# A change to a kernel

A Trainium2 kernel in raw Bass. Each change is traced through the code before it is run; then its result is given, and at the end why.

## The inputs

From the reference program:

~~~python
D_MODEL = 1024
BATCH = 1
SEQ = 512
DEPTH = 2
CTX_LEN = 256
GRID_W = 64
N_MOD = 9
ATTN_WIDTH = 512
CONV_WIDTH = 256
FOURIER_WIDTH = 256
MIX_WIDTH = ATTN_WIDTH + CONV_WIDTH + FOURIER_WIDTH
N_HEADS = 4
HEAD_DIM = 64
V_DIM = 2 * HEAD_DIM
QK_WIDTH = N_HEADS * 2 * HEAD_DIM
V_WIDTH = N_HEADS * V_DIM
ATTN_IN = 2 * QK_WIDTH + V_WIDTH
CONV_IN = 2 * CONV_WIDTH
IN_WIDTH = ATTN_IN + CONV_IN + FOURIER_WIDTH
CONV_K = 31
FOURIER_GROUPS = 4
FOURIER_GDIM = FOURIER_WIDTH // FOURIER_GROUPS
D_FF = 2816
ROPE_BASE = 10000.0
ROT_AXIS = HEAD_DIM // 2
Q_BLOCK = 128
EPS = 1e-6
kernel_name = "hybrid_diffattn_conformer_fnet_macaron_dit"
~~~

The reference program's inputs, by name, type and shape:

~~~text
x: float32 [1, 512, 1024]
c: float32 [1, 1024]
ctx: float32 [1, 256, 1024]
c_ctx: float32 [1024]
w_ada: float32 [2, 1024, 9216]
b_ada: float32 [2, 9216]
g_ffn1: float32 [2, 1024]
g_mix: float32 [2, 1024]
g_ffn2: float32 [2, 1024]
w_ffn1_gate: float32 [2, 1024, 2816]
w_ffn1_up: float32 [2, 1024, 2816]
w_ffn1_down: float32 [2, 2816, 1024]
w_ffn2_gate: float32 [2, 1024, 2816]
w_ffn2_up: float32 [2, 1024, 2816]
w_ffn2_down: float32 [2, 2816, 1024]
w_in: float32 [2, 1024, 2304]
lambda_q1: float32 [2, 64]
lambda_k1: float32 [2, 64]
lambda_q2: float32 [2, 64]
lambda_k2: float32 [2, 64]
g_subln: float32 [2, 128]
w_dw: float32 [2, 31, 256]
b_dw: float32 [2, 256]
g_conv_ln: float32 [2, 256]
b_conv_ln: float32 [2, 256]
w_pw: float32 [2, 256, 256]
b_pw: float32 [2, 256]
w_fourier: float32 [2, 256, 256]
b_fourier: float32 [2, 256]
w_out: float32 [2, 1024, 1024]
g_final: float32 [1024]
~~~

## The kernel

This version passes the check below. Parts that the changes do not touch are left out, as marked.

~~~python
import math
from contextlib import ExitStack
import numpy as np
import concourse.bass as bass
from concourse import mybir
DEPTH = 2
D = 1024
LAT, CTX = 512, 256
TOK = LAT + CTX
KD = D // 128
FF = 2816
GW = 256
NG = FF // GW
HEADS = 4
HD = 64
QKW = 512
CONVW = 256
TAPS = 31
# ... lines 19 to 22 left out
RING = 3
TILE = 2048
# ... lines 25 to 29 left out
ROW = {}
_at = 0
for _name, _n in (("b_ada", 72), ("g_ffn1", 8), ("g_mix", 8), ("g_ffn2", 8), ("g_subln", 1), ("b_dw", 2),
                  ("g_conv_ln", 2), ("b_conv_ln", 2), ("b_pw", 2), ("b_fourier", 2)):
    ROW[_name] = (_at, _n)
# ... lines 35 to 43 stand in the diff
    return ONLY_LAT if norm >= 5 else BOTH
PIECES = ((0, LAT, 0), (LAT, CTX, 1), (0, LAT // 2, 0), (LAT // 2, LAT // 2, 0))
def seg_order(q):
# ... lines 47 to 74 left out
class Plan:
# ... lines 76 to 82 left out
        self.split = {}
# ... lines 84 to 87 left out
    def slot(self, key, bank=None):
        if bank is None:
            bank = self.bank
            self.bank = (bank + 1) % 8
        self.slots[key] = (self.n, bank, self.uses[bank])
        self.n += 1
        self.uses[bank] += 1
    def tile(self, key, split=True):
        self.raw[key] = len(self.tiles)
        self.tiles.append(key)
        if split:
            self.split[key] = self.nsplit
            self.nsplit += 1
    def used(self, key, slot):
        self.lastuse[key] = slot
    def ada(self, blocks):
# ... lines 104 to 109 stand in the diff
                    self.slot(("stat", 0, s))
# ... lines 111 to 120 stand in the diff
            self.slot(("side", f, g), (self.bank + 4) % 8)
    def ffn(self, f):
        ns = len(segs_of((0, 2, 3, 5)[f]))
        after = (1, 3, 4, 6)[f]
# ... lines 125 to 144 left out
            self.tile(("G", f, 0))
# ... lines 146 to 149 left out
            self.tile(("G", f, g))
# ... lines 151 to 163 left out
    def mix(self, l):
# ... lines 165 to 229 left out
        for v, s in out_order(l):
# ... lines 231 to 234 left out
            self.used(("out", l, v), ("out", l, 2 * v + 1, s))
        self.slot(("stat", 3 * l + 2, seg_order(3 * l + 2)[1]))
    def build(self):
# ... lines 238 to 245 stand in the diff
            self.mix(l)
            self.ffn(2 * l + 1)
        for t in OUT_ORDER:
            for half in range(2):
                self.slot(("xout", t, half))
# ... lines 251 to 253 left out
def trunk(nc, a):
    F, R = mybir.dt.float32, mybir.dt.float32r
    ALU, ACT, AX = mybir.AluOpType, mybir.ActivationFunctionType, mybir.AxisListType
    plan = Plan()
    ctx = ExitStack()
    with ctx:
        used = [0]
        used[0] = (nc.sbuf_base + 31) // 32 * 32
        def at(name, shape, dt, offset):
            return nc.alloc_sbuf_tensor_at(name, shape, dt, offset=offset, align_bytes=4)
        def sb(name, shape, dt=F):
            t = at(name, shape, dt, used[0])
            used[0] += 4 * math.prod(shape[1:])
            return t
        xT = sb("xT", [128, KD, TOK])
        h_at = used[0]
        h_hi = sb("h_hi", [128, KD, TOK], R)
# ... lines 271 to 277 stand in the diff
        rope_c = sb("rope_c", [128, LAT])
# ... lines 279 to 285 stand in the diff
        gate = sb("gate", [128, DEPTH, 3, KD, 2])
        gsub = sb("gsub", [128, DEPTH])
        epsc = sb("epsc", [128, 1])
        neglam = sb("neglam", [128, DEPTH])
        nb = sb("nb", [128, 2, 2])
        sums = sb("sums", [128, 2, 2])
        rs = sb("rs", [128, 2, 2])
        M = (used[0] + 31) // 32 * 32
        S3 = 4 * TOK
        hid_hi = at("hid_hi", [128, 2, 2, TOK], R, M)
        hid_lo = at("hid_lo", [128, 2, 2, TOK], R, M + 4 * S3)
        sil = at("sil", [128, 2, TOK], F, M + 8 * S3)
        prod = at("prod", [128, 2, TOK], F, M + 10 * S3)
        sq = at("sq", [128, 2, TOK], F, M + 12 * S3)
        std = at("std", [128, TOK], F, M + 2 * S3)
        rstd = at("rstd", [128, TOK], F, M + 3 * S3)
        tn = at("tn", [128, 2, TOK], F, M + 6 * S3)
        sqsum = at("sqsum", [128, TOK], F, M + 8 * S3)
        cpad = at("cpad", [128, KD, 32], F, M + 9 * S3)
# ... lines 305 to 314 stand in the diff
        kT = at("kT", [128, HEADS, TOK], F, M)
        qT = at("qT", [128, HEADS, TOK], F, M + 4 * S3)
        vN = at("vN", [128, TOK // 128, QKW], F, M + 8 * S3)
        xN = at("xN", [128, TOK // 128, CONVW], F, M + 12 * S3)
        yline = at("yline", [128, 2, LINE], F, M + 14 * S3)
        acc_at = M + 14 * S3 + 4 * 2 * LINE
        acc = at("acc", [128, 2, LINE - 2 * HALF], F, (acc_at + 31) // 32 * 32)
# ... lines 322 to 333 left out
        ps = ctx.enter_context(nc.psum_tensor("ps", [128, 8, 512], F))
        pflat = ps[:].rearrange("p b n -> p (b n)")
        def sem(name):
            return ctx.enter_context(nc.semaphore(name))
        products = sem("products")
        bank_free = [sem(f"bank_free{b}") for b in range(8)]
# ... lines 340 to 346 stand in the diff
        ctx_landed = sem("ctx_landed")
        out_landed = [sem(f"out_landed{i}") for i in range(2)]
# ... lines 349 to 352 left out
        cpad_ready = sem("cpad_ready")
        side_landed = [sem(f"side_landed{i}") for i in range(2)]
        side_summed = sem("side_summed")
        side_done = sem("side_done")
# ... lines 357 to 382 left out
        lam_dot = sem("lam_dot")
        lam_exp = sem("lam_exp")
        pad_zeroed = sem("pad_zeroed")
        block = ctx.enter_context(nc.Block())
        def lin(value, key, g, it):
# ... lines 388 to 390 left out
            step = value(key(g + 2)) - v
# ... lines 392 to 396 left out
        def wait_products(eng, key, g=None, it=None):
            eng.wait_ge(products, number(key) if g is None else lin(number, key, g, it))
        def wait_bank(pe, key, g=None, it=None):
            k0 = key if g is None else key(g)
            use = plan.slots[k0][2]
            if use or it is not None:
                pe.wait_ge(bank_free[plan.slots[k0][1]], use if g is None else lin(lambda k: plan.slots[k][2], key, g, it))
        def wait_freed(eng, key, g=None, it=None):
            k0 = key if g is None else key(g)
            eng.wait_ge(bank_free[plan.slots[k0][1]], freed(key) if g is None else lin(freed, key, g, it))
        def bank_of(key):
            return plan.slots[key][1]
        def pt(key, n=512):
            return ps[:, plan.slots[key][1], 0:n]
        def raw_of(key):
            return raw[plan.raw[key] % RING]
        arrived, total = {}, [0] * RING
        for key in plan.tiles:
            total[plan.raw[key] % RING] += 16 * {"conv": 2, "W": 4}.get(key[0], 1)
            arrived[key] = total[plan.raw[key] % RING]
        def wait_landed(eng, key, g=None, it=None):
# ... lines 418 to 432 left out
        def side_number(key):
            return side_list.index(key)
        consts = []
        def load_sizes(key):
            dst = raw_of(key)
            k = key[0]
            if k == "ada":
                _, l, b, half = key
                return [(a["w_ada"][l, 512 * half:512 * half + 512, 512 * b:512 * b + 512]
                         .rearrange("(k p) n -> p k n", p=128), dst[:].rearrange("p (k n) -> p k n", k=4))]
            if k in ("C", "S"):
                src = a["dft_cos"] if k == "C" else a["dft_sin"]
# ... lines 445 to 460 left out
            if k == "out":
                at_, src = 256 * key[2], a["w_out"]
            else:
                at_ = {"four": 2048, "V": 1024, "K": 512, "Q": 0}[k] + (256 * key[2] if k != "four" else 0)
                src = a["w_in"]
# ... lines 466 to 473 left out
        def _(sp):
            def load_tokens(t, landed):
                src = a["x"][0, 128 * t:128 * t + 128, :] if t < 4 else a["ctx"][0, 128 * (t - 4):128 * (t - 4) + 128, :]
                sp.dma_start(xnat[:, t, :], src).then_inc(landed, 16)
# ... lines 478 to 489 stand in the diff
                    return
                old = plan.tiles[t]
                if old in plan.split:
                    sp.wait_ge(w_split, plan.split[old] + 1)
                elif old[0] == "ada" and old[3] == 0:
                    sp.wait_ge(ada_half, FIRST_BLOCKS.index(old[2]) + 1)
                else:
                    wait_products(sp, plan.lastuse[old])
            def load(key):
                release(key)
                if key[0] in "GUD":
                    pairs = [(ffn_source(key[1], key[0], GW * key[2]), ffn_dst(key))]
                else:
                    pairs = load_sizes(key)
                for i, (src, dst) in enumerate(pairs):
                    sp.dma_start(dst, src).then_inc(raw_landed[plan.raw[key] % RING], 16)
            def ffn_dst(key):
                return raw_of(key)[:].rearrange("p (k n) -> p k n", k=2 if key[0] == "D" else KD)
            def in_loop(f, k, g, it):
                key = (k, f, g)
                old, later = plan.tiles[plan.raw[key] - RING], plan.tiles[plan.raw[(k, f, g + 2)] - RING]
                was, step = plan.split[old] + 1, plan.split[later] - plan.split[old]
                sp.wait_ge(w_split, it * step + was)
                sp.dma_start(ffn_dst(key), ffn_source(f, k, it * (2 * GW) + GW * g))\
                    .then_inc(raw_landed[plan.raw[key] % RING], 16)
            def side(f, g, quarters, it=None):
                if g not in SIDE_GROUPS[f]:
                    return
                l, b = SIDE_GROUPS[f][g]
                n = side_number((f, g))
                for q in quarters:
                    done = 16 * n + 4 * (q - 1)
                    if it is None:
                        if done > 0:
                            sp.wait_ge(side_summed, done)
                        src = a["w_ada"][l, 256 * q:256 * q + 256, 512 * b:512 * b + 512]
                    else:
                        sp.wait_ge(side_summed, it * 32 + done)
# ... lines 528 to 534 stand in the diff
                    f = key[1]
                    with sp.Fori(0, 3) as it:
                        for g in (3, 4):
                            in_loop(f, "G", g, it)
                            in_loop(f, "U", g, it)
                            in_loop(f, "D", g - 1, it)
                            side(f, g - 1, (2, 3), it)
                            side(f, g, (0, 1), it)
                    i += 18
# ... lines 544 to 549 stand in the diff
                if key[0] == "U" and key[2] == 0:
# ... lines 551 to 557 stand in the diff
                    side(f, g + 1, (0, 1))
            for i, t in enumerate(OUT_ORDER):
                wait_freed(sp, ("xout", t, 1))
                sp.dma_start(a["out"][0, 128 * t:128 * t + 128, :], onat[:, i % 2, :]).then_inc(out_landed[i % 2], 16)
            for i in range(2):
                sp.wait_ge(out_landed[i], 16 * (LAT // 128 // 2))
        @block.gpsimd
        def _(pool):
# ... lines 566 to 573 left out
            def attention_help(l):
# ... lines 575 to 587 left out
                for h in range(HEADS):
                    for s, (o, n) in enumerate(ms):
                        pool.wait_ge(mix_hi_done, before + h * ns + s + 1)
                        nc.gpsimd.tensor_tensor(h_lo[:, h, o:o + n], qT[:, h, o:o + n], h_hi[:, h, o:o + n].bitcast(F),
                                                ALU.subtract).then_inc(mix_ready, 1)
            for q in range(3 * DEPTH + 1):
# ... lines 594 to 598 left out
                for s, j in square_order(q):
# ... lines 600 to 604 left out
                    o, n = PIECES[s][:2]
                    pool.wait_ge(sq_done, sqcount(q, s, j))
                    if j > 1:
# ... lines 608 to 613 stand in the diff
            mm(out, wh, xl, start=False, stop=False)
            return mm(out, wl, xh, start=False, stop=stop)
        def wk(key, k):
# ... lines 617 to 619 left out
        def _(pe):
# ... lines 621 to 624 left out
            def stat(q, s):
                o, n = PIECES[s][:2]
                wait_bank(pe, ("stat", q, s))
                pe.wait_ge(squares_added, addcount(q, s, KD - 1))
                mm(pt(("stat", q, s), n), ones[:], sqsum[:, o:o + n], start=True, stop=True).then_inc(products, 1)
# ... lines 630 to 645 stand in the diff
                            last.then_inc(ada_half, 1)
                    last.then_inc(products, 1)
                    if n:
                        turn(blocks[n - 1])
                turn(blocks[-1])
            def turn(b):
                wait_freed(pe, ("ada", 0, b))
# ... lines 653 to 658 left out
                last.then_inc(products, 1)
            def ffn(f):
                q = NORM_OF[f]
                ss = segs_of(q)
                def gate_up(g, it=None):
                    for c in range(2):
                        for w in "gu":
# ... lines 666 to 670 left out
                            for k in range(KD):
                                for s, (o, n) in enumerate(ss):
# ... lines 673 to 675 left out
                                    if k == KD - 1:
                                        last.then_inc(products, 1)
# ... lines 678 to 715 left out
                def side(g, it=None):
                    if g not in SIDE_GROUPS[f]:
                        return
                    key = lambda x: ("side", f, x)
                    n16 = 16 * (side_number((f, g)) + 1)
                    pe.wait_ge(side_summed, n16 if it is None else it * 32 + n16)
                    wait_bank(pe, key, g, it)
                    rows = side_acc[:].rearrange("p v (j q n) -> p q (v j) n", q=4, n=32)
                    for q in range(4):
                        last = mm(ps[32 * q:32 * q + 32, bank_of(key(g)), 0:256].rearrange("p (j n) -> p j n", n=32),
                                  ones[:, 0:32], rows[:, q], start=True, stop=True, skip_group_check=True)
                    last.then_inc(products, 1)
# ... lines 728 to 888 left out
            def attention(l):
# ... lines 890 to 895 left out
                for i in range(steps_of(l)):
                    if i < len(us):
# ... lines 898 to 913 left out
                        last.then_inc(products, 1)
                    def turn_p(half):
# ... lines 916 to 924 left out
                        last.then_inc(products, 1)
                    if 0 <= i - 2 < len(us):
                        turn_p(0)
                    if 0 <= i - 3 < len(us):
# ... lines 929 to 939 left out
                        if t == ms[s][1] // 128 - 1:
                            last.then_inc(products, 1)
                    if 0 <= i - 2 < len(us) and us[i - 2][1] == 0:
                        turn_p(1)
# ... lines 944 to 949 stand in the diff
                pe.wait_ge(ctx_landed if s else x_landed, 16 * (n // 128))
                for j in range(KD):
                    key = ("xin", s, j)
                    wait_bank(pe, key)
                    for t in range(n // 128):
                        last = nc.tensor.transpose(ps[:, bank_of(key), 128 * t:128 * t + 128],
# ... lines 956 to 965 stand in the diff
                ffn(2 * l)
                mix(l)
                ffn(2 * l + 1)
            for i, t in enumerate(OUT_ORDER):
                pe.wait_ge(y_done, KD * (i // 2 + 1))
                for half in range(2):
# ... lines 972 to 976 left out
                    last.then_inc(products, 1)
        act_fn = nc.scalar.activation
# ... lines 979 to 985 left out
        def _(act):
            steps = [0]
            def split(key, g=None, it=None):
# ... lines 989 to 991 left out
                if s >= RING:
# ... lines 993 to 995 left out
                    else:
                        step = number(plan.lastuse[split_keys[plan.split[key(g + 2)] - RING]]) - number(old)
                        act.wait_ge(products, number(old) if it is None else it * step + number(old))
                act_fn(w_hi[s % RING][:], raw_of(k0)[:], ACT.Copy).then_inc(w_hi_done, 1)
# ... lines 1000 to 1006 left out
            def root(q, s):
# ... lines 1008 to 1010 left out
                act_fn(std[:, o:o + n], pt(key, n), ACT.Sqrt, bias=epsc[:], scale=1.0 / D).then_inc(bank_free[bank_of(key)], 1)
            def high(q, s, js=range(KD)):
                o, n, v = PIECES[s]
                for j in js:
                    act.wait_ge(t_done, hcount(q, j, s))
                    act_fn(h_hi[:, j, o:o + n], tn[:, j % 2, o:o + n], ACT.Identity,
# ... lines 1017 to 1025 stand in the diff
                    key = ("ada", 0, b)
                    if b == 3:
                        split(("G", 0, 0))
                    wait_products(act, key)
                    n = FIRST_BLOCKS.index(b)
                    if n >= 2:
                        wait_products(act, ("adaT", 0, FIRST_BLOCKS[n - 2]))
                    act_fn(part[:, n % 2, :], pt(key), ACT.Copy).then_inc(bank_free[bank_of(key)], 1)
            def ffn(f, nxt):
                ss = segs_of(NORM_OF[f])
                def hidden(g, it=None):
                    pieces = sorted(last_slots(f)) if g == 0 else range(len(ss))
                    for c in range(2):
                        for s, (o, n) in [(s, PIECES[s][:2]) for s in pieces]:
                            wait_products(act, lambda x: ("g", f, x, c, s), g, it)
                            act_fn(sil[:, c, o:o + n], pt(("g", f, g, c, s), n), ACT.Silu)\
                                .then_inc(bank_free[bank_of(("g", f, g, c, s))], 1)
# ... lines 1043 to 1046 left out
                        act_fn(hid_hi[:, g % 2, c, 0:last_o], prod[:, c, 0:last_o], ACT.Copy).then_inc(hid_hi_done, 1)
# ... lines 1048 to 1083 left out
            def mix(l):
# ... lines 1085 to 1136 left out
                def beside(i):
# ... lines 1138 to 1151 left out
                    if i == CONV_PW - 1:
                        g0, b0 = ROW["g_conv_ln"][0], ROW["b_conv_ln"][0]
# ... lines 1154 to 1176 left out
                for i in range(steps_of(l)):
                    if 0 <= i - 2 < len(us):
                        u = i - 2
                        h, s, t = us[u]
                        for half in range(2 if s == 0 else 1):
# ... lines 1182 to 1184 left out
                            act_fn(pT[:, u % 2, k0:k0 + n, :], ps[:, 6, 0:128 * n].rearrange("p (k n) -> p k n", k=n),
                                   ACT.Copy).then_inc(bank_free[6], 1)
# ... lines 1187 to 1202 left out
                for h in range(HEADS):
                    for s, (o, n) in enumerate(ms):
                        act.wait_ge(ht_done, hbefore + h * ns + s + 1)
                        act_fn(h_hi[:, h, o:o + n], qT[:, h, o:o + n], ACT.Copy).then_inc(mix_hi_done, 1)
# ... lines 1207 to 1220 left out
                high(q, first, (2, 3, 4))
                square(q, second, 6)
                high(q, first, (5, 6, 7))
# ... lines 1224 to 1249 stand in the diff
                ffn(2 * l + 1, [("G", 2 * l + 2, 0), ("U", 2 * l + 2, 0)] if l < DEPTH - 1 else [])
            for i, t in enumerate(OUT_ORDER):
                if i >= 2:
                    act.wait_ge(out_landed[i % 2], 16 * (i // 2))
                for half in range(2):
                    key = ("xout", t, half)
                    wait_products(act, key)
                    act_fn(onat[:, i % 2, 512 * half:512 * half + 512], pt(key), ACT.Copy)\
                        .then_inc(bank_free[bank_of(key)], 1)
        dve_ = nc.vector
        tt, stt = dve_.tensor_tensor, dve_.scalar_tensor_tensor
        @block.vector
        def _(dve):
            steps = [0]
            def step(ins):
                ins.then_inc(dve_step, 1)
                steps[0] += 1
                return steps[0]
            def settle(back=0):
                if steps[0] - back > 0:
                    dve.wait_ge(dve_step, steps[0] - back)
            def split(key, g=None, it=None):
# ... lines 1272 to 1276 left out
                tt(w_lo[s % RING][:], raw_of(k0)[:], w_hi[s % RING][:].bitcast(F), ALU.subtract).then_inc(w_split, 1)
            def over_rms(q, s):
                o, n = PIECES[s][:2]
                wait_freed(dve, ("stat", q, s))
                step(dve_.reciprocal(rstd[:, o:o + n], std[:, o:o + n]))
                settle()
            def scaled(q, s, js=range(KD)):
                o, n, v = PIECES[s]
                for j in js:
                    if j >= 2:
                        dve.wait_ge(h_ready, hcount(q, j - 2, s))
                    stt(out=tn[:, j % 2, o:o + n], in0=xT[:, j, o:o + n], scalar=amul[:, q // 3, q % 3, j, v:v + 1],
                        in1=rstd[:, o:o + n], op0=ALU.mult, op1=ALU.mult).then_inc(t_done, 1)
                    if j:
                        low(q, s, j - 1)
                    if j == KD - 1:
                        low(q, s, j)
            def low(q, s, j):
                o, n, v = PIECES[s]
                dve.wait_ge(h_hi_done, hcount(q, j, s))
                stt(out=h_lo[:, j, o:o + n], in0=tn[:, j % 2, o:o + n], scalar=mod[:, q // 3, 24 * (q % 3) + j, v:v + 1],
                    in1=h_hi[:, j, o:o + n].bitcast(F), op0=ALU.add, op1=ALU.subtract).then_inc(h_ready, 1)
            def ada(blocks):
                for b in blocks:
                    key = ("adaT", 0, b)
                    wait_products(dve, key)
                    dve_.tensor_copy(mod[:, 0, 4 * b:4 * b + 4, :],
# ... lines 1304 to 1309 stand in the diff
            def shift_scale(l, i):
                m = slice(24 * i, 24 * i + 16)
                for v in range(2):
                    step(tt(mod[:, l, m, v], mod[:, l, m, v], vcol[:, l, m], ALU.add))
                settle()
                g0 = ROW[("g_ffn1", "g_mix", "g_ffn2")[i]][0]
# ... lines 1316 to 1319 left out
            def gates(l, i):
                m = slice(24 * i + 16, 24 * i + 24)
                for v in range(2):
                    step(tt(mod[:, l, m, v], mod[:, l, m, v], vcol[:, l, m], ALU.add))
                settle()
                step(dve_.tensor_scalar(gate[:, l, i, :, :], mod[:, l, m, :], 1.0 if i == 1 else 0.5, None, ALU.mult))
                settle()
            def ffn(f):
                ss = segs_of(NORM_OF[f])
                i = 2 * (f % 2)
                def side(g, quarters, it=None):
                    if g not in SIDE_GROUPS[f]:
                        return
                    n = side_number((f, g))
                    def counted(extra):
                        return 16 * n + extra if it is None else it * 32 + (16 * n + extra)
                    for q in quarters:
                        landed = 16 * (2 * n + q // 2 + 1)
                        dve.wait_ge(side_landed[q % 2], landed if it is None else it * 64 + landed)
                        for k in range(2):
                            for v in range(2):
                                w, c = side_raw[q % 2][:, k, :], ccol[:, v, 2 * q + k:2 * q + k + 1]
                                m = 4 * q + 2 * k + v
                                if m < 2:
                                    ins = dve_.tensor_scalar(side_acc[:, v, :], w, c, None, ALU.mult)
                                else:
                                    dve.wait_ge(side_summed, counted(m - 1))
                                    ins = stt(out=side_acc[:, v, :], in0=w, scalar=c, in1=side_acc[:, v, :],
                                              op0=ALU.mult, op1=ALU.add)
                                ins.then_inc(side_summed, 1)
# ... lines 1350 to 1364 left out
                def hidden(g, it=None):
                    pieces = sorted(last_slots(f)) if g == 0 else range(len(ss))
                    side(g, (0, 1), it)
                    for c in range(2):
# ... lines 1369 to 1373 left out
                        for s, (o, n) in [(s, PIECES[s][:2]) for s in pieces]:
                            wait_freed(dve, lambda x: ("g", f, x, c, s), g, it)
                            wait_products(dve, lambda x: ("u", f, x, c, s), g, it)
                            tt(prod[:, c, o:o + n], sil[:, c, o:o + n], pt(("u", f, g, c, s), n), ALU.mult)\
                                .then_inc(bank_free[bank_of(("u", f, g, c, s))], 1)
# ... lines 1379 to 1382 left out
                def add(g, js, it=None):
                    for j in js:
                        for s, (o, n) in enumerate(ss):
                            wait_products(dve, lambda x: ("d", f, x, j, s), g, it)
                            stt(out=xT[:, j, o:o + n], in0=pt(("d", f, g, j, s), n), scalar=gate[:, f // 2, i, j, s:s + 1],
                                in1=xT[:, j, o:o + n], op0=ALU.mult, op1=ALU.add)\
                                .then_inc(bank_free[bank_of(("d", f, g, j, s))], 1)
                def add_one(j, s):
# ... lines 1391 to 1393 left out
                    stt(out=xT[:, j, o:o + n], in0=pt(key, n), scalar=gate[:, f // 2, i, j, v:v + 1],
                        in1=xT[:, j, o:o + n], op0=ALU.mult, op1=ALU.add).then_inc(bank_free[bank_of(key)], 1)
                def groups(g, it=None):
# ... lines 1397 to 1403 left out
                    add(g - 1, range(SIDE_AT + 1, KD), it)
                    split(lambda x: ("D", f, x), g, it)
                split(("G", f, 1))
                hidden(0)
# ... lines 1408 to 1413 stand in the diff
                groups_last = NG - 2
                hidden(groups_last)
                add(groups_last - 1, range(0, 2))
                split(("G", f, NG - 1))
# ... lines 1418 to 1435 left out
                if q == 3 * DEPTH:
# ... lines 1437 to 1439 left out
                    for s in (first, second):
# ... lines 1441 to 1443 left out
                        for j in range(KD):
                            stt(out=xT[:, j, o:o + n], in0=xT[:, j, o:o + n], scalar=ccol[:, 2, j:j + 1],
                                in1=rstd[:, o:o + n], op0=ALU.mult, op1=ALU.mult).then_inc(y_done, 1)
                    return
                if SIDE_GROUPS[f]:
                    dve.wait_ge(side_done, side_number((f, max(SIDE_GROUPS[f]))) + 1)
# ... lines 1450 to 1457 left out
                scaled(q, second)
            def mix(l):
                ms = mix_segs(l)
                ns = len(ms)
# ... lines 1462 to 1468 stand in the diff
                rest = iter([("conv", l, 0), ("conv", l, 1), ("four", l), ("Q", l, 0), ("Q", l, 1), ("K", l, 0), ("K", l, 1),
                             ("out", l, 0), ("out", l, 1), ("out", l, 2), ("out", l, 3)])
                for _ in range(3):
                    split(next(rest))
                for c in range(2):
                    for s, (o, n) in enumerate(ms):
# ... lines 1475 to 1478 left out
                        tt(yline[:, c, at0:at0 + n], pt(key, n), yline[:, c, at0:at0 + n], ALU.mult)\
                            .then_inc(bank_free[bank_of(key)], 1)
                    split(next(rest))
                settle()
                for c in range(2):
                    for s in range(ns):
                        wait_freed(dve, ("conva", l, c, s))
# ... lines 1486 to 1492 stand in the diff
                            continue
                        settle(0 if tap == TAPS - 1 and c == 1 else 1)
                        ins = stt(out=acc[:, c, 0:n_line], in0=src, scalar=w, in1=acc[:, c, 0:n_line], op0=ALU.mult, op1=ALU.add)
                        if tap < TAPS - 1:
                            step(ins)
                        else:
                            ins.then_inc(acc_ready, 1)
# ... lines 1500 to 1502 left out
                for h in range(HEADS):
# ... lines 1504 to 1511 left out
                    tt(krope[:], krope[:], rope_s[:], ALU.mult).then_inc(bank_free[bank_of(key)], 1)
                    wait_freed(dve, key)
                    settle()
                    tt(kT[:, h, 0:LAT], kT[:, h, 0:LAT], krope[:], ALU.add).then_inc(k_ready, 1)
# ... lines 1516 to 1533 left out
                def pad_q(h):
# ... lines 1535 to 1537 left out
                    for st in range(2):
                        r = slice(64 * st, 64 * st + 64)
                        ins = dve_.tensor_scalar(qpad[r, h % 2, st, 0:all_n], qT[r, h, 0:all_n], HD ** -0.5, None, ALU.mult)
# ... lines 1541 to 1560 left out
                def beside(i):
                    for s, (o, n) in enumerate(ms):
                        ao = 0 if s == 0 else C_CTX - HALF
                        if i == CONV_MEAN + s:
# ... lines 1565 to 1567 left out
                            for c in range(2):
                                ins = stt(out=acc[:, c, ao:ao + n], in0=pt(key, n), scalar=-1.0 / CONVW,
# ... lines 1570 to 1612 left out
                def add_out(j, s):
# ... lines 1614 to 1616 left out
                    stt(out=xT[:, j, o:o + n], in0=pt(key, n), scalar=gate[:, l, 1, j, v:v + 1], in1=xT[:, j, o:o + n],
                        op0=ALU.mult, op1=ALU.add).then_inc(bank_free[bank_of(key)], 1)
# ... lines 1619 to 1638 left out
            dve_.memset(cpad[:], 0.0).then_inc(pad_zeroed, 1)
            def take_tokens(s):
                o, n = BOTH[s]
                for j in range(KD):
# ... lines 1643 to 1681 stand in the diff
                ffn(2 * l)
                mix(l)
                ffn(2 * l + 1)
# ... lines 1685 to 1691 stand in the diff
        ang = 2.0 * np.pi * ((i[:, None] * i[None, :]) % n) / n
        return (np.cos(ang) * norm).astype(np.float32), (np.sin(ang) * norm).astype(np.float32)
# ... lines 1694 to 1710 left out
    sel = np.zeros((128, 2), np.float32)
# ... lines 1712 to 1715 left out
WEIGHTS = ("x", "ctx", "w_ada", "w_ffn1_gate", "w_ffn1_up", "w_ffn1_down", "w_ffn2_gate", "w_ffn2_up", "w_ffn2_down",
           "w_in", "w_pw", "w_fourier", "w_out")
def kernel(**inputs):
# ... lines 1719 to 1721 left out
    arr = {k: np.ascontiguousarray(inputs[k]) for k in WEIGHTS}
    def stack(parts):
# ... lines 1724 to 1730 stand in the diff
    a = {k: nc.dram_tensor(f"in_{k}", v.shape, mybir.dt.from_np(v.dtype), kind="ExternalInput").ap() for k, v in arr.items()}
    a["out"] = nc.dram_tensor("out_0", (1, LAT, D), mybir.dt.float32, kind="ExternalOutput").ap()
    trunk(nc, a)
    r = run_bass_kernel_spmd(nc, [{f"in_{k}": v for k, v in arr.items()}], core_ids=[0])
    return r.results[0]["out_0"]
~~~

## The check

Each version is built for the chip and then run in the instruction-level simulator with its race detector on. The run must end, and the outputs must be finite and agree with the reference within bounds. A version can fail by a data race, a semaphore race, a deadlock, NaN or inf, wrong values, a read of memory that it has not written, or a refusal by the build. The simulator fills memory that was never written with NaN and refuses most reads of bytes that still belong to an earlier tile. The race detector takes semaphore waits and drains, with what follows from them, as order. Queue order serves between TensorE's matmuls and transposes, except in the row-tile case below; on another engine it does not order a compute instruction's write after an earlier compute instruction's read, whatever the distance. It also counts as data races, when nothing orders them, two engines on one PSUM bank and 32-partition quadrant, reads included; two matmuls from different row tiles of one tiling mode into one bank and quadrant; and two Pool instructions in which different Q7 cores both read or both write the same 16 partitions, the cores being counted from each operand's start partition. A wait on an engine's compute instruction covers its earlier compute instructions. Most reads of SBUF or PSUM bytes last written under another tensor's name are refused, padding included.

## Change 1, to the kernel above

~~~diff
--- before.py
+++ after.py
@@ -35,9 +35,10 @@
     _at += _n
 NROW = _at
 NADA = 9 * D // 512
-FIRST_BLOCKS = (0, 1, 2, 3, 4, 5, NADA - 1)
+FIRST_BLOCKS = (0, 1, 2, 3, 4, 5)
 BEFORE, BETWEEN = FIRST_BLOCKS[:4], FIRST_BLOCKS[4:]
-SIDE_GROUPS = ({g: (0, 6 + g) for g in range(NG)}, {g: (1, g - 1) for g in range(1, NG)},
+IN_RING = [(4, 0), (4, 1), (5, 0)]
+SIDE_GROUPS = ({g: (0, 6 + g) for g in range(NG)}, {g: (1, g - 1) if g else (0, NADA - 1) for g in range(NG)},
                {g: (1, NG - 2 + g) for g in range(1, NADA - (NG - 1) + 1)}, {})
 SIDE_AT = 5
 def segs_of(norm):
@@ -104,6 +105,9 @@
         def bank(i):
             return (self.bank + i) % 8 if blocks is BETWEEN else None
         for n, b in enumerate(blocks):
+            if b == 2:
+                for i in range(3):
+                    self.slot(("vec", i))
             if b == 3:
                 self.tile(("G", 0, 0))
                 for s in seg_order(0):
@@ -111,10 +115,10 @@
             self.slot(("ada", 0, b), bank(n % 2))
             if n:
                 self.slot(("adaT", 0, blocks[n - 1]), bank(2 + (n - 1) % 2))
-            self.tile(("ada", 0, b, 0), split=False)
-            self.tile(("ada", 0, b, 1), split=False)
-            self.used(("ada", 0, b, 0), ("ada", 0, b))
-            self.used(("ada", 0, b, 1), ("ada", 0, b))
+            for half in range(2):
+                if (b, half) in IN_RING:
+                    self.tile(("ada", 0, b, half), split=False)
+                    self.used(("ada", 0, b, half), ("ada", 0, b))
         self.slot(("adaT", 0, blocks[-1]), bank(2 + (len(blocks) - 1) % 2))
     def side(self, f, g):
         if g in SIDE_GROUPS[f]:
@@ -238,8 +242,8 @@
         for s in (1, 0):
             for j in range(KD):
                 self.slot(("xin", s, j))
-            for i in range(4 if s else 0):
-                self.slot(("vec", i))
+            if s:
+                self.slot(("vec", 3))
         self.ada(BEFORE)
         for l in range(DEPTH):
             self.ffn(2 * l)
@@ -271,7 +275,9 @@
         h_lo_at = used[0]
         h_lo = sb("h_lo", [128, KD, TOK], R)
         raw = [sb(f"raw{i}", [128, TILE]) for i in range(RING)]
+        w_hi_at = used[0]
         w_hi = [sb(f"w_hi{i}", [128, TILE], R) for i in range(RING)]
+        w_lo_at = used[0]
         w_lo = [sb(f"w_lo{i}", [128, TILE], R) for i in range(RING)]
         ones = sb("ones", [128, 128])
         ident = sb("ident", [128, 128])
@@ -279,7 +285,7 @@
         rope_s = sb("rope_s", [128, LAT])
         dft = sb("dft", [128, 2, 128])
         vcol = sb("vcol", [128, DEPTH, NROW])
-        wdw = sb("wdw", [128, DEPTH, TAPS, 2])
+        wdw = sb("wdw", [128, 128])
         ccol = sb("ccol", [128, 3, KD])
         mod = sb("mod", [128, DEPTH, 72, 2])
         amul = sb("amul", [128, DEPTH, 3, KD, 2])
@@ -305,10 +311,15 @@
         side_raw = [at(f"side_raw{i}", [128, 2, 512], F, M + 14 * S3 + 4096 * i) for i in range(2)]
         side_acc = at("side_acc", [128, 2, 512], F, M + 14 * S3 + 8192)
         side_col = at("side_col", [128, 8, 32], F, M + 12 * S3)
+        ada_places = [h_at, h_at + 4 * TILE, h_at + 8 * TILE, h_lo_at, h_lo_at + 4 * TILE, h_lo_at + 8 * TILE,
+                      w_hi_at + 8 * TILE, w_lo_at + 8 * TILE, M + 14 * S3]
+        ada_homes = [(b, half) for b in BEFORE for half in range(2)] + [(5, 1)]
+        ada_buf = {key: at(f"ada_buf{i}", [128, TILE], F, ada_places[i]) for i, key in enumerate(ada_homes)}
         sel = at("sel", [128, 2], F, M + 9 * S3 + 1024)
         lamw = at("lamw", [128, 4], F, M + 9 * S3 + 1024 + 8)
         xnat = at("xnat", [128, TOK // 128, D], F, M)
-        vstage = at("vstage", [128, 4, 128], F, M + 10 * S3)
+        vstage = at("vstage", [128, 3, 128], F, M + 10 * S3)
+        tapstage = at("tapstage", [128, 128], F, M + 9 * S3 + 1024 + 64)
         lamv = at("lamv", [128, DEPTH, 4, HD], F, M + 10 * S3 + 2048)
         lamp = at("lamp", [128, HD], F, M + 10 * S3 + 2048 + 2048)
         part = at("part", [128, 2, 512], F, M + 10 * S3)
@@ -340,7 +351,10 @@
         raw_landed = [sem(f"raw_landed{i}") for i in range(RING)]
         w_hi_done = sem("w_hi_done")
         w_split = sem("w_split")
+        ada_landed = {key: sem(f"ada_landed{i}") for i, key in enumerate(ada_homes)}
         const_landed = sem("const_landed")
+        cond_landed = sem("cond_landed")
+        taps_landed = sem("taps_landed")
         ident_landed = sem("ident_landed")
         tables_landed = sem("tables_landed")
         x_landed = sem("x_landed")
@@ -478,12 +492,22 @@
             sp.dma_start(ident[:], a["ident"]).then_inc(ident_landed, 16)
             for t in (4, 5):
                 load_tokens(t, ctx_landed)
-            for src, dst in ((a["vec0"], vstage[0:NROW, 0, :]), (a["vec1"], vstage[0:NROW, 1, :]),
-                             (a["vecw"], vstage[0:4 * TAPS, 2, :]), (a["vecc"], vstage[0:3 * KD, 3, :]), (a["sel"], sel[:]),
-                             (a["lams"].broadcast_to((128, DEPTH * 4 * HD)), lamv[:].rearrange("p l i n -> p (l i n)"))):
-                sp.dma_start(dst, src).then_inc(const_landed, 16)
+            for src, dst in ((a["vecc"], vstage[0:3 * KD, 2, :]), (a["sel"], sel[:])):
+                sp.dma_start(dst, src).then_inc(cond_landed, 16)
             for t in range(4):
                 load_tokens(t, x_landed)
+            def load_ada(b, half):
+                src = a["w_ada"][0, 512 * half:512 * half + 512, 512 * b:512 * b + 512]
+                sp.dma_start(ada_buf[(b, half)][:].rearrange("p (k n) -> p k n", k=4),
+                             src.rearrange("(k p) n -> p k n", p=128)).then_inc(ada_landed[(b, half)], 16)
+            for b in BEFORE[:3]:
+                for half in range(2):
+                    load_ada(b, half)
+                if b == 0:
+                    for src, dst in ((a["vec0"], vstage[0:NROW, 0, :]), (a["vec1"], vstage[0:NROW, 1, :]),
+                                     (a["lams"].broadcast_to((128, DEPTH * 4 * HD)), lamv[:].rearrange("p l i n -> p (l i n)"))):
+                        sp.dma_start(dst, src).then_inc(const_landed, 16)
+                    sp.dma_start(tapstage[:], a["vecw"]).then_inc(taps_landed, 16)
             def release(key):
                 t = plan.raw[key] - RING
                 if t < 0:
@@ -528,7 +552,10 @@
                         src = a["w_ada"][l, 256 * q:256 * q + 256, bass.ds(it * 1024 + 512 * b, 512)]
                     sp.dma_start(side_raw[q % 2][:], src.rearrange("(k p) n -> p k n", p=128)).then_inc(side_landed[q % 2], 16)
             order = list(plan.tiles)
-            i = 0
+            load(("G", 0, 0))
+            for half in range(2):
+                load_ada(3, half)
+            i = 1
             while i < len(order):
                 key = order[i]
                 if key[0] == "G" and key[2] == 3:
@@ -544,6 +571,9 @@
                     continue
                 load(key)
                 i += 1
+                if key == ("ada", 0, 5, 0):
+                    wait_products(sp, ("xin", 0, KD - 1))
+                    load_ada(5, 1)
                 if key == ("U", 0, 0):
                     for dst, name in ((rope_c[:], "rope_cos"), (rope_s[:], "rope_sin"), (dft[:], "dft_groups")):
                         sp.dma_start(dst, a[name]).then_inc(tables_landed, 16)
@@ -551,7 +581,11 @@
                     f = key[1]
                     if f == 1:
                         wait_products(sp, ("O", 0, HEADS - 1, len(mix_segs(0)) - 1))
-                    side(f, 0, (0, 1))
+                    if f:
+                        side(f, 0, (0, 1))
+                if key[0] == "G" and key[1:] == (0, 1):
+                    wait_products(sp, ("ada", 0, 5))
+                    side(0, 0, (0, 1))
                 if key[0] == "D":
                     f, g = key[1], key[2]
                     side(f, g, (2, 3))
@@ -608,6 +642,7 @@
                         pool.wait_ge(squares_added, addcount(q, s, j - 1))
                     nc.gpsimd.tensor_tensor(sqsum[:, o:o + n], sqsum[:, o:o + n], sq[:, j % 2, o:o + n], ALU.add)\
                         .then_inc(squares_added, 1)
+        VECTORS = ((NROW, vstage[:, 0, :]), (NROW, vstage[:, 1, :]), (128, tapstage[:]), (3 * KD, vstage[:, 2, :]))
         mm = nc.tensor.matmul
         def mm3(out, wh, wl, xh, xl, start, stop):
             mm(out, wh, xh, start=start, stop=False)
@@ -630,16 +665,24 @@
             def ada(blocks):
                 pe.wait_ge(cpad_ready, 4)
                 for n, b in enumerate(blocks):
+                    if b == 2:
+                        pe.wait_ge(const_landed, 16 * 3)
+                        turn_vector(0)
+                        turn_vector(1)
+                        pe.wait_ge(taps_landed, 16)
+                        turn_vector(2)
                     if b == 3:
                         for s in seg_order(0):
                             stat(0, s)
                     key = ("ada", 0, b)
                     wait_bank(pe, key)
                     for k in range(KD):
-                        if k % 4 == 0:
+                        q, home = k % 4, (b, k // 4)
+                        if k % 4 == 0 and home in IN_RING:
                             wait_landed(pe, key + (k // 4,))
-                        q = k % 4
-                        src = raw_of(key + (k // 4,))[:].rearrange("p (k n) -> p k n", k=4)
+                        elif k % 4 == 0:
+                            pe.wait_ge(ada_landed[home], 16)
+                        src = (raw_of(key + (k // 4,)) if home in IN_RING else ada_buf[home])[:].rearrange("p (k n) -> p k n", k=4)
                         last = mm(ps[32 * q:32 * q + 32, bank_of(key), :], cpad[:, k, :], src[:, q, :],
                                   start=(k < 4), stop=(k >= 4), skip_group_check=True)
                         if k == 3:
@@ -944,6 +987,10 @@
                     for key in extras(l, i):
                         extra(key)
                 pe.wait_ge(exp_done, e_before + 2 * len(us))
+            def turn_vector(i):
+                wait_bank(pe, ("vec", i))
+                n, src = VECTORS[i]
+                nc.tensor.transpose(ps[:, bank_of(("vec", i)), 0:n], src[0:n], ident[0:n, 0:n]).then_inc(products, 1)
             pe.wait_ge(ident_landed, 16)
             for s in (1, 0):
                 o, n = BOTH[s]
@@ -956,10 +1003,8 @@
                                                    xnat[:, o // 128 + t, 128 * j:128 * j + 128], ident[:])
                     last.then_inc(products, 1)
                 if s:
-                    pe.wait_ge(const_landed, 16 * N_CONST)
-                    for i, n in enumerate((NROW, NROW, 2 * 2 * TAPS, 3 * KD)):
-                        wait_bank(pe, ("vec", i))
-                        nc.tensor.transpose(ps[:, bank_of(("vec", i)), 0:n], vstage[0:n, i, :], ident[0:n, 0:n]).then_inc(products, 1)
+                    pe.wait_ge(cond_landed, 16 * 2)
+                    turn_vector(3)
             pe.wait_ge(pool_const, 2)
             ada(BEFORE)
             for l in range(DEPTH):
@@ -1017,9 +1062,13 @@
                            bias=mod[:, q // 3, 24 * (q % 3) + j, v:v + 1], scale=1.0).then_inc(h_hi_done, 1)
             def ada(blocks):
                 for b in blocks:
-                    if b == 1:
+                    if b == 0:
                         for s, j in square_order(0):
                             square(0, s, j)
+                    if b == 2:
+                        take_vector(0, vcol[:, 0, :])
+                        take_vector(1, vcol[:, 1, :])
+                        take_vector(2, wdw[:])
                     if b == 3:
                         for s in seg_order(0):
                             root(0, s)
@@ -1224,26 +1273,26 @@
                 square(q, second, 7)
                 root(q, second)
                 high(q, second)
-            for i, (n, dst) in enumerate(((NROW, vcol[:, 0, :]), (NROW, vcol[:, 1, :]),
-                                          (4 * TAPS, wdw[:].rearrange("p l t c -> p (l t c)")),
-                                          (3 * KD, ccol[:].rearrange("p i k -> p (i k)")))):
+            def take_vector(i, dst):
                 wait_products(act, ("vec", i))
-                act_fn(dst, ps[:, bank_of(("vec", i)), 0:n], ACT.Copy).then_inc(bank_free[bank_of(("vec", i))], 1)
+                act_fn(dst, ps[:, bank_of(("vec", i)), 0:VECTORS[i][0]], ACT.Copy).then_inc(bank_free[bank_of(("vec", i))], 1)
+            take_vector(3, ccol[:].rearrange("p i k -> p (i k)"))
             act.wait_ge(pool_const, 2)
             wait_freed(act, ("vec", 3))
-            act.wait_ge(lam_dot, 1)
-            act_fn(lamw[:, 0:2 * DEPTH], lamw[:, 0:2 * DEPTH], ACT.Exp).then_inc(lam_exp, 1)
             act.wait_ge(pad_zeroed, 1)
             for v in range(2):
                 act_fn(cpad[:, :, v], ccol[:, v, :], ACT.Silu).then_inc(cpad_ready, 1)
                 act_fn(ccol[:, v, :], ccol[:, v, :], ACT.Silu).then_inc(cpad_ready, 1)
             ada(BEFORE)
+            act.wait_ge(lam_dot, 1)
+            act_fn(lamw[:, 0:2 * DEPTH], lamw[:, 0:2 * DEPTH], ACT.Exp).then_inc(lam_exp, 1)
             high(0, 1, (0,))
             split(("U", 0, 0))
             high(0, 1, (1,))
             high(0, 1, range(2, KD))
+            high(0, 0, range(0, 5))
             ada(BETWEEN)
-            high(0, 0)
+            high(0, 0, range(5, KD))
             for l in range(DEPTH):
                 ffn(2 * l, [("V", l, 0), ("V", l, 1)])
                 mix(l)
@@ -1304,6 +1353,7 @@
                                      ps[:, bank_of(key), 0:8].rearrange("p (j v) -> p j v", v=2)).then_inc(bank_free[bank_of(key)], 1)
                     if b == 1:
                         over_rms(0, 1)
+                        over_rms(0, 0)
                         split(("G", 0, 0))
                 for b in blocks:
                     wait_freed(dve, ("adaT", 0, b))
@@ -1408,6 +1458,9 @@
                 split(("U", f, 1))
                 split(("D", f, 0))
                 side_end(0)
+                if f == 1:
+                    dve.wait_ge(side_done, side_number((1, 0)) + 1)
+                    gates(0, 2)
                 with dve.Fori(0, (NG - 3) // 2) as it:
                     groups(1, it)
                     groups(2, it)
@@ -1462,7 +1515,8 @@
                 n_line = LAT if ns == 1 else LAT + HALF + CTX
                 gates(l, 1)
                 shift_scale(l, 2)
-                gates(l, 2)
+                if l:
+                    gates(l, 2)
                 for c in range(2):
                     for at0 in (0, C_LAT + LAT, C_CTX + CTX)[:ns + 1]:
                         step(dve_.memset(yline[:, c, at0:at0 + HALF], 0.0))
@@ -1486,7 +1540,7 @@
                 b0 = ROW["b_dw"][0]
                 for tap in range(TAPS):
                     for c in range(2):
-                        w = wdw[:, l, tap, c:c + 1]
+                        w = wdw[:, 62 * l + 2 * tap + c:62 * l + 2 * tap + c + 1]
                         src = yline[:, c, tap:tap + n_line]
                         if tap == 0:
                             step(dve_.tensor_scalar(acc[:, c, 0:n_line], src, w, vcol[:, l, b0 + c:b0 + c + 1], ALU.mult, ALU.add))
@@ -1643,39 +1697,42 @@
                     key = ("xin", s, j)
                     wait_products(dve, key)
                     dve_.tensor_copy(xT[:, j, o:o + n], pt(key, n)).then_inc(bank_free[bank_of(key)], 1)
+            def lambda_dots():
+                dve.wait_ge(const_landed, 16 * 3)
+                for l in range(DEPTH):
+                    for i in range(2):
+                        settle()
+                        step(tt(lamp[:], lamv[:, l, 2 * i, :], lamv[:, l, 2 * i + 1, :], ALU.mult))
+                        settle()
+                        ins = dve_.reduce_sum(lamw[:, 2 * l + i:2 * l + i + 1], lamp[:], AX.X)
+                        if l == DEPTH - 1 and i == 1:
+                            ins.then_inc(lam_dot, 1)
+                        else:
+                            step(ins)
+            def lambdas():
+                dve.wait_ge(lam_exp, 1)
+                for l in range(DEPTH):
+                    step(tt(neglam[:, l:l + 1], lamw[:, 2 * l + 1:2 * l + 2], lamw[:, 2 * l:2 * l + 1], ALU.subtract))
+                    settle()
+                    step(dve_.tensor_scalar(neglam[:, l:l + 1], neglam[:, l:l + 1], -LAM_INIT[l], None, ALU.add))
+                    wait_freed(dve, ("vec", l))
+                    g0 = ROW["g_subln"][0]
+                    step(dve_.tensor_scalar(gsub[:, l:l + 1], vcol[:, l, g0:g0 + 1], 1.0 - LAM_INIT[l], None, ALU.mult))
             take_tokens(1)
-            dve.wait_ge(const_landed, 16 * N_CONST)
-            for l in range(DEPTH):
-                for i in range(2):
-                    settle()
-                    step(tt(lamp[:], lamv[:, l, 2 * i, :], lamv[:, l, 2 * i + 1, :], ALU.mult))
-                    settle()
-                    ins = dve_.reduce_sum(lamw[:, 2 * l + i:2 * l + i + 1], lamp[:], AX.X)
-                    if l == DEPTH - 1 and i == 1:
-                        ins.then_inc(lam_dot, 1)
-                    else:
-                        step(ins)
-            dve.wait_ge(lam_exp, 1)
-            for l in range(DEPTH):
-                step(tt(neglam[:, l:l + 1], lamw[:, 2 * l + 1:2 * l + 2], lamw[:, 2 * l:2 * l + 1], ALU.subtract))
-                settle()
-                step(dve_.tensor_scalar(neglam[:, l:l + 1], neglam[:, l:l + 1], -LAM_INIT[l], None, ALU.add))
-                wait_freed(dve, ("vec", l))
-                g0 = ROW["g_subln"][0]
-                step(dve_.tensor_scalar(gsub[:, l:l + 1], vcol[:, l, g0:g0 + 1], 1.0 - LAM_INIT[l], None, ALU.mult))
             take_tokens(0)
+            dve.wait_ge(cpad_ready, 4)
+            lambda_dots()
+            ada(BEFORE)
             for i in range(4):
                 wait_freed(dve, ("vec", i))
-            dve.wait_ge(cpad_ready, 4)
-            ada(BEFORE)
             shift_scale(0, 0)
             scaled(0, 1, (0, 1))
             split(("U", 0, 0))
             scaled(0, 1, range(2, KD))
-            over_rms(0, 0)
+            scaled(0, 0)
             ada(BETWEEN)
             gates(0, 0)
-            scaled(0, 0)
+            lambdas()
             for l in range(DEPTH):
                 if l:
                     gates(l, 0)
@@ -1685,7 +1742,6 @@
 LAM_INIT = [0.8 - 0.6 * math.exp(-0.3 * l) for l in range(DEPTH)]
 SWAP = [(i + 16) % 32 for i in range(32)]
 SMALL = ("dft_cos", "dft_sin", "dft_cos_ctx", "dft_sin_ctx")
-N_CONST = 6
 def shape_tables():
     def dft(n, norm):
         i = np.arange(n)
@@ -1724,7 +1780,7 @@
         return np.ascontiguousarray(np.concatenate([np.asarray(p).reshape(-1, 128) for p in parts], axis=0))
     for l in range(DEPTH):
         arr[f"vec{l}"] = stack([np.asarray(inputs[n])[l] for n in ROW])
-    arr["vecw"] = stack([inputs["w_dw"]])
+    arr["vecw"] = stack([inputs["w_dw"], np.zeros((128 - 4 * TAPS, 128), np.float32)])
     arr["vecc"] = stack([inputs["c"], inputs["c_ctx"], inputs["g_final"]])
     arr["lams"] = np.ascontiguousarray(np.stack([np.asarray(inputs[n]) for n in ("lambda_q1", "lambda_k1", "lambda_q2", "lambda_k2")], axis=1)).reshape(1, -1)
     arr.update(shape_tables())
~~~

### Trace

1. The diff, in order.
- `FIRST_BLOCKS` drops block 17, which becomes side group 0 of ffn 1. `IN_RING` keeps three half-blocks in the raw ring.
- Plan: slots ("vec",0..2) move to before block b==2; ("vec",3) stays behind the ctx xin slots. Ring tiles exist only for (4,0), (4,1), (5,0).
- `w_hi_at`, `w_lo_at` are names only. `wdw` becomes [128,128].
- `ada_buf` (nine tensors of 8192 B) lies over h_hi, h_lo, w_hi[2], w_lo[2] and M+14*S3. `vstage` shrinks to 3 rows; `tapstage` is new.
- New semaphores `ada_landed`, `cond_landed`, `taps_landed`.
- sp: vecc and sel load first; vec0, vec1, lams and vecw load after block 0's halves. (3,*) loads after ("G",0,0), (5,1) later. Side loads of ffn 0 move.
- PE: vec 0..2 transposes move into `ada` at b==2; vec 3 stays early.
- ACT: squares move to b==0, `take_vector` to b==2, the lambda Exp to after `ada(BEFORE)`; `high(0,0)` is split.
- DVE: `over_rms(0,0)` is earlier; lambda dots sit behind `cpad_ready`; `lambdas` is later; `gates(0,2)` moves into ffn 1; the tap index is flat.
- Host: vecw is padded to 128 rows; `N_CONST` goes.

2. Block 17 supplies mod columns 68..71, part of gate 2 of layer 0 (64..71). `gates(0,2)` now runs in ffn 1 after `dve.wait_ge(side_done, side_number((1, 0)) + 1)`. Its readers are ffn 1's final adds, which come later. Does l=1 lose a gate? `if l: gates(l, 2)` keeps it. Closed, apart from the omitted lines of `side_end`.

3. Are the nine places big enough? h_hi holds 8*768*4 = 24576 B = 3*8192. w_hi[2] starts at 2*8192 = 8*TILE. At M+14*S3, two side_raw buffers make 8192 B, so the last place ends where side_acc begins. All fit.

4. `wdw` indexing: the old layout was l, tap, c with strides 62, 2, 1, and the new index is 62*l + 2*tap + c, at most 123. vecw is 124 rows plus 4 zero rows, 128 in all. The transpose of `tapstage` is 128 by 128, so every column is written.

5. The area from M+9*S3, with S3 = 3072: cpad takes 0..1023, sel 1024..1031, lamw 1032..1047, tapstage 1088..1599. They are disjoint, and sqsum ends at M+9*S3.

6. The area from M+10*S3: vstage [128,3,128] takes bytes 0..1535. lamv takes 2048..4095 (2*4*64*4). lamp takes 4096..4351. part [128,2,512] takes 0..4095, with part[:,0] on 0..2047 and part[:,1] on 2048..4095. So part[:,0] covers all of vstage, and part[:,1] covers lamv. Which waits keep them apart?

7. In the old code PE waited for `const_landed` at `16 * N_CONST` and transposed every vstage row before `ada(BEFORE)`. A product of ada block 0 therefore implied both landed constants and finished transposes. ACT also waited for `lam_dot` before `ada`, which protected lamv. The change removes both.

8. Block 0 in the new code. sp issues `load_ada(0,0)`, `load_ada(0,1)`, then `a["vec0"]` into vstage[:,0] and `a["vec1"]` into vstage[:,1], with no wait in the printed lines. PE at n=0 waits for cpad_ready 4 and the two `ada_landed` semaphores at 16, multiplies, and increments products. ACT then runs `wait_products(act, ("ada", 0, 0))` and `act_fn(part[:, 0, :], pt(key), ACT.Copy)`.

9. Is the vec0 DMA ordered against that ACT write by any chain? PE first waits for const_landed at b==2. DVE waits for it in `lambda_dots`, but ACT's block 0 waits on nothing from DVE after that point: cpad_ready is ACT's own, and pad_zeroed comes earlier. `ada_landed[(0,1)]` is another DMA's semaphore. The Trainium skill's DMA page says completion is not FIFO per issuing engine, and in any case vec0 is issued after that DMA. So the DMA write of vstage rows 0 and 1 and ACT's write of part[:,0] touch the same bytes with nothing between them.

10. Could the later reads still be right? PE at b==2 executes `turn_vector(0)`, reading vstage[:,0]. By then ACT has written part[:,0] for block 0, because turn(0) ran at n=1 behind `wait_freed(pe, ("ada", 0, b))`. If vec0 landed early, as a small load probably does against products that need 2 MiB of weights, vstage holds block 0's partial sums under another name. If it landed late, it overwrites part while turn(0) may be reading it. Either case is faulty, and the unordered write pair exists in both.

11. vstage[:,2] (vecc) takes bytes 1024..1535. It is transposed by `turn_vector(3)` before `ada`, so the block 0 product orders that read. Closed.

12. Block 1: ACT writes part[:,1] over lamv after the ada 1 product. DVE reads lamv in `lambda_dots`. ACT waits for `lam_dot` only after `ada(BEFORE)`, and PE's block 1 needs only its bank and its landed halves. No printed wait orders the lamv reads before this write: a second race of the same kind.

13. Squares at b==0 write sq at M+12*S3 and, for j 0, sqsum at M+8*S3, both clear of xnat (0..8*S3), and std is written only at b==3. `high(0,1)` writes h_hi after the DVE has taken the adaT results of blocks 0..3, so PE's reads of ada_buf are over.

14. Could DVE's full `scaled(0, 0)` before `ada(BETWEEN)` hang against ACT's `high(0, 0, range(5, KD))` after it? ACT's blocks 4 and 5 need PE products, and an adaT only if n>=2: n is 4 and 5, so adaT of 2 and 3, both done earlier. PE's share of ffn 0 and the bank waits are partly left out, so this is not settled. It would come later in any case.

15. Weighing: the first overlap met is ACT's part[:,0] write at block 0 against the vec0/vec1 DMA writes. It is unordered on every schedule. The refused or wrong read at `turn_vector(0)` comes only afterwards, at block 2. The forecast is a data race report.

Verdict before the run: it fails with a data race (chance of passing: 4 in 100).

### Result

The version failed with a data race.

~~~text
RaceCondition: Single-core race (core 0)
WRITE(part_108) without proper synchronization with prior op WRITE(vstage_104) that updates const_landed to 16, but this WRITE only waited on const_landed >= 0. The prior op is SDMA packets on HWDGE queue of SP (qSPDynamicHW) engines 0 (#11 on engine 0).
Prior Instruction I-141 :  SP DMACopy out=[dt.float32@vstage_104_set:[[384, 107], [1, 128]]] in=[dt.float32@in_vec0_set:[[128, 107], [1, 128]]] queue=qSPDynamicHW mode=Copy oob_is_err=True cce_op=AluOpType.bypass single_packet=False ant_dge_precooked=True  update:S[const_landed]+=16
Current Instruction I-11381 : ACT Activation wait:S[products]>=18 out=[dt.float32@part_108_set:[[1024, 128], [1, 512]]] in=[dt.float32@ps_set+512:[[4096, 128], [1, 512]], 0, 1, 0] func=ActivationFunctionType.Copy  update:S[bank_free1]++1
~~~

## Trying a fix

Step 9 found it: the write of `part_108` at `products` >= 18 is ACT's copy for block 0, and `vstage_104` is the `vec0` DMA counted by `const_landed`. Step 12's `lamv` race shares the cause. Separate bytes for `part` cure both without delaying either engine.

~~~diff
--- before.py
+++ after.py
@@ -323,5 +323,5 @@
         lamv = at("lamv", [128, DEPTH, 4, HD], F, M + 10 * S3 + 2048)
         lamp = at("lamp", [128, HD], F, M + 10 * S3 + 2048 + 2048)
-        part = at("part", [128, 2, 512], F, M + 10 * S3)
+        part = at("part", [128, 2, 512], F, M + 14 * S3 + 8192)
         kT = at("kT", [128, HEADS, TOK], F, M)
         qT = at("qT", [128, HEADS, TOK], F, M + 4 * S3)
~~~

`part` now fills the 4096 bytes of `side_acc`, just behind the 8192 bytes of the (5, 1) buffer, so no new space is needed. DVE first writes `side_acc` in ffn 0, after the product of the last `adaT` has ended PE's reads of `part`. The risk lies in left-out tensors there, the moved `side` loads, the wait on `side_done` in ffn 1 and the split of `high(0, 0)`, none of which the first run reached. Chance of passing: 76 in 100.

The patched version passed the check.

The run confirms that moving `part` removes the reported race, and it met nothing further at the places the forecast feared; the patched version was not run on a chip. The patch cures the fault: it adds no wait and gives up no part of the change. The same line takes `part` off `lamv` too, though no run showed that race alone. No printed place is left to mend for this slip.

## Why change 1 failed

The deciding rule is the check's: only semaphore waits and drains, with what follows from them, order a DMA against an engine. Before the change, PE's wait for `16 * N_CONST` and its transposes of `vstage`, both ahead of `ada(BEFORE)`, made the overlap safe. A chip is harmed too: `part` can destroy landed `vec0` rows that `turn_vector(0)` reads later, or `vec0` can overwrite `part` before `turn(0)` reads it (not run).

The trace in hindsight. The forecast was right; steps 6 to 9 decided it. Two statements are false, without effect on the verdict. Step 2 calls the readers of that gate ffn 1's final adds, but every `add` of ffn 1 reads `gate[:, f // 2, i, j, s:s + 1]`, those in the `Fori` loop included. The order still holds, because `gates(0, 2)` stands before that loop, whose `groups(1, it)` holds the first add. Step 13 says that PE's reads of `ada_buf` are over once DVE has taken the `adaT` results of blocks 0 to 3. That holds for the eight buffers of `BEFORE`; the (5, 1) buffer is read later, in `ada(BETWEEN)`, but it lies at `M + 14 * S3`, clear of `h_hi`. Step 12's second race, `part[:, 1, :]` over `lamv`, follows from the code but no run showed it. Step 5 tested `lamw` only against its neighbours and `sqsum`. `sil` spans `M + 8 * S3` to `M + 10 * S3`, so it covers `lamw`, which `lambdas()` reads on DVE just before ffn 0. The patched version leaves `lamw` there and passed, so that overlap raised no report; what orders it likely stands in left-out lines. Step 14 rested on left-out lines too; the patched version keeps that order and did not hang.

To carry over. When a change delays loads or reads of staging buffers and moves their waits, list every tensor placed over those bytes and find, for each write, a wait chain that still covers the late DMA and its readers.
